# A change to a kernel

A Trainium2 kernel in Tile for eight cores. Each change is traced through the code before it is run; then its result is given, and at the end why.

## The inputs

From the reference program:

~~~python
D_MODEL = 1024
BATCH = 1
SEQ = 512
DEPTH = 1
RET_HEADS = 4
RET_QK_DIM = 128
RET_V_DIM = 256
RET_CHUNK = 128
RET_QK_WIDTH = RET_HEADS * RET_QK_DIM
RET_V_WIDTH = RET_HEADS * RET_V_DIM
ROPE_BASE = 10000.0
SGU_GROUPS = 4
SGU_GROUP_DIM = 256
SGU_CHUNK = 128
SGU_WIDTH = SGU_GROUPS * SGU_GROUP_DIM
IN_WIDTHS = (RET_QK_WIDTH, RET_QK_WIDTH, RET_V_WIDTH, RET_V_WIDTH, SGU_WIDTH, SGU_WIDTH, D_MODEL, D_MODEL)
IN_WIDTH = 7168
IN_SPLITS = (512, 1024, 2048, 3072, 4096, 5120, 6144)
PEER_HEADS = 8
PEER_N_KEYS = 128
PEER_N_EXPERTS = PEER_N_KEYS * PEER_N_KEYS
PEER_KEY_DIM = 256
PEER_HALF = PEER_KEY_DIM // 2
PEER_TOPK = 16
PEER_TOKEN_BLOCK = 128
N_MOD = 6
EPS = 1e-6
kernel_name = "hybrid_retention_sgu_peer_block"
_first_inputs = setup_float32
_narrow_inputs = setup_float32
~~~

The reference program's inputs, by name, type and shape, before any split over the cores:

~~~text
x: bfloat16 [1, 512, 1024]
c: bfloat16 [1, 1024]
w_ada: bfloat16 [1, 1024, 6144]
b_ada: bfloat16 [1, 6144]
norm1_g: bfloat16 [1, 1024]
w_in: bfloat16 [1, 1024, 7168]
ret_gn_g: bfloat16 [1, 1024]
sgu_ln_g: bfloat16 [1, 1024]
sgu_ln_b: bfloat16 [1, 1024]
sgu_w: bfloat16 [1, 4, 128, 128]
sgu_b: bfloat16 [1, 4, 128]
w_ret_out: bfloat16 [1, 1024, 1024]
w_sgu_out: bfloat16 [1, 1024, 1024]
w_out: bfloat16 [1, 1024, 1024]
norm2_g: bfloat16 [1, 1024]
peer_w_q: bfloat16 [1, 1024, 2048]
peer_sub_keys: bfloat16 [1, 8, 2, 128, 128]
peer_u: bfloat16 [1, 16384, 1024]
peer_v: bfloat16 [1, 16384, 1024]
final_g: bfloat16 [1024]
~~~

## The kernel

This version passes the check below.

~~~python
import math
import ml_dtypes
import numpy as np
import concourse.bass as bass
from concourse import mybir
F32 = mybir.dt.float32
BF = mybir.dt.bfloat16
U32 = mybir.dt.uint32
U16 = mybir.dt.uint16
AF = mybir.ActivationFunctionType
OP = mybir.AluOpType
AX = mybir.AxisListType
ALL = [list(range(8))]
EPS = 1e-6
NEG = -3.0e38
def input_shard_spec():
    e8 = ("core_a", "core_b", "hbm")
    e4 = ("core_a", "core_b")
    return {
        "ret_gn_g": (None, e8),
        "sgu_ln_g": (None, e8),
        "sgu_ln_b": (None, e8),
        "sgu_w": (None, e4, None, None),
        "sgu_b": (None, e4, None),
        "peer_w_q": (None, None, e8),
        "peer_sub_keys": (None, e8, None, None, None),
        "peer_u": (None, e8, None),
        "peer_v": (None, e8, None),
    }
def _tables():
    bf = ml_dtypes.bfloat16
    t = {}
    t["id_f"] = np.eye(128, dtype=np.float32)
    pos = np.arange(512, dtype=np.float32)
    inv = (10000.0 ** (-np.arange(64, dtype=np.float32) * 2.0 / 128)).astype(np.float32)
    ang = pos[:, None] * inv[None, :]
    cs = np.stack([np.cos(ang), np.sin(ang)], 1).astype(np.float32)
    t["rot"] = np.ascontiguousarray(cs.reshape(4, 128, 2, 64).transpose(1, 2, 0, 3))
    gam = 1.0 - 2.0 ** (-5.0 - np.arange(4, dtype=np.float64))
    j = np.arange(128)[:, None]
    t["tri"] = (np.arange(128)[None, :] >= j).astype(np.float32)
    gp = np.stack([gam[r // 2] ** (pos - 256) for r in range(8)])
    gt = np.stack([gp * 128 ** -0.5, 1.0 / gp], 1).reshape(8, 2, 4, 128)
    t["gam"] = np.ascontiguousarray(gt.transpose(0, 3, 1, 2).reshape(8, 128, 8)).astype(np.float32)
    t["cb"] = np.ascontiguousarray(np.stack(
        [np.eye(128), np.tril(np.ones((128, 128))), np.tile(np.arange(128.0)[None], (128, 1))], 1
    )).astype(np.float32).astype(bf)
    sel = np.zeros((128, 8, 128), np.float32)
    for R in range(8):
        for tt in range(16):
            for b in range(8):
                sel[R * 16 + tt, b, tt * 8 + b] = 1.0
    t["sel"] = sel.astype(bf)
    m = np.arange(128)
    t["same"] = (m[:, None] // 8 == m[None, :] // 8).astype(np.float32) / 1024.0
    t["blk"] = (np.arange(8)[:, None] == m[None, :] % 8).astype(np.float32)
    return t
GROUPS = [(0, 1, 16), (1, 2, 8), (2, 3, 5), (3, 4, 4), (4, 5, 3), (5, 8, 2), (8, 16, 1)]
NC_ = 50
def kernel(tc, ins, outs):
    nc = tc.nc
    V, S, T, P, D = nc.vector, nc.scalar, nc.tensor, nc.gpsimd, nc.sync
    out = outs[0]
    tabs = {k: nc.inline_tensor(v, name="tab_" + k) for k, v in _tables().items()}
    def tt(o, a, b, op, eng=None):
        return (eng or V).tensor_tensor(out=o, in0=a, in1=b, op=op)
    def ts(o, a, s1, s2, op0, op1=None, eng=None):
        if op1 is None:
            return (eng or V).tensor_scalar(out=o, in0=a, scalar1=s1, scalar2=None, op0=op0)
        return (eng or V).tensor_scalar(out=o, in0=a, scalar1=s1, scalar2=s2, op0=op0, op1=op1)
    def act(o, i, f, **kw):
        return S.activation(out=o, in_=i, func=f, **kw)
    def mm(o, l, r, start, stop):
        return T.matmul(o, l, r, start=start, stop=stop)
    def coll(o, i, pre=None, post=None, **kw):
        with tc.collective(replica_groups=ALL, shared_outs=[o], sems=1) as cc:
            (recv,) = cc.sems
            if pre:
                pre()
            inc = cc.remote_dma_broadcast_einops(o, i, remote_sem=recv, **kw)
            if post:
                post()
            cc.wait_inc(recv, inc, acquire=[o])
    with (
        tc.sbuf_pool(name="cst", bufs=1) as cp,
        tc.sbuf_pool(name="big", bufs=1) as bp,
        tc.psum_pool(name="ps", bufs=4) as pp,
        nc.allow_non_contiguous_dma(reason="small strided vectors"),
        tc.manual_schedule(engines=None),
    ):
        cur = {}
        def at(region, name, shape, dt):
            size = int(np.prod(shape[1:])) * mybir.dt.size(dt)
            size = (size + 31) // 32 * 32
            base, end = REG[region]
            off = cur.get(region, base)
            cur[region] = off + size
            assert off + size <= end, (region, name, off + size, end)
            return bp.tile(shape, dt, name=name, offset=off)
        K = 1024
        REG = {
            "ut": (0, 32 * K),
            "p1": (32 * K, 100 * K),
            "w3": (100 * K, 148 * K),
            "px": (32 * K, 50 * K),
            "v": (32 * K, 64 * K),
            "p4": (64 * K, 84 * K),
            "rx": (148 * K, 156 * K),
            "tk": (64 * K, 70 * K),
            "fc": (96 * K, 100 * K),
            "hA": (84 * K, 92 * K),
            "ql": (92 * K, 96 * K),
        }
        def ct(name, shape, dt):
            return cp.tile(shape, dt, name=name)
        def ps(shape, dt=F32, tag="ps", bufs=None, name="pst"):
            if tag in ("pg", "pu"):
                bufs = 2
            return pp.tile(shape, dt, name=name, tag=tag, bufs=bufs)
        cT = ct("cT", [128, 8], BF)
        D.dma_start(out=cT[:], in_=ins["c"][0].rearrange("(p k) -> p k", k=8))
        x = at("p1", "x", [128, 4, 1024], BF)
        xv = ins["x"][0].rearrange("(c p) d -> p c d", p=128)
        wada1 = at("p1", "wada1", [128, 8, 256], BF)
        wa = ins["w_ada"][0].rearrange("(p k) n -> p k n", k=8)
        cb = ct("cb", [128, 3, 128], BF)
        D.dma_start(out=x[:, 0, :], in_=xv[:, 0, :])
        D.dma_start(out=cb[:], in_=tabs["cb"][:, :, :])
        D.dma_start(out=x[:, 1, :], in_=xv[:, 1, :])
        idb, tril, iota = cb[:, 0, :], cb[:, 1, :], cb[:, 2, :]
        pid = D.partition_id()
        for z in range(2):
            D.dma_start(out=wada1[:, 4 * z:4 * z + 4], in_=wa[:, 4 * z:4 * z + 4, bass.ds(pid * 256, 256)])
        bada = ct("bada", [1, 768], BF)
        D.dma_start(out=bada[:, 0:256], in_=ins["b_ada"][:, bass.ds(pid * 256, 256)])
        D.dma_start(out=x[:, 2, :], in_=xv[:, 2, :])
        D.dma_start(out=x[:, 3, :], in_=xv[:, 3, :])
        grow = ct("grow", [16, 128], BF)
        for z, key in enumerate(("norm1_g", "norm2_g")):
            D.dma_start(out=grow[8 * z:8 * z + 8, :], in_=ins[key][0].rearrange("(k p) -> k p", p=128))
        junk = at("p1", "junk", [128, 2, 1024], BF)
        diag = at("p1", "diag", [128, 4, 2, 128], BF)
        w1 = at("p1", "w1", [128, 8, 512], BF)
        wi = ins["w_in"][0].rearrange("(k p) n -> p k n", p=128)
        hd = pid // 2
        def load_w1(s, off):
            D.dma_start(out=w1[:, :, s * 128:(s + 1) * 128], in_=wi[:, :, bass.ds(off, 128)])
        load_w1(0, pid * 128 + 4096)
        tri = ct("tri", [128, 128], F32)
        gmt = ct("gmt", [128, 2, 4], F32)
        gng = ct("gng", [128, 1], BF)
        lng = ct("lng", [128, 128], BF)
        lnb = ct("lnb", [128, 128], BF)
        ws = ct("ws", [128, 128], BF)
        bs = ct("bs", [1, 128], BF)
        D.dma_start(out=lng[:], in_=ins["sgu_ln_g"][:, :].to_broadcast([128, 128]))
        D.dma_start(out=lnb[:], in_=ins["sgu_ln_b"][:, :].to_broadcast([128, 128]))
        D.dma_start(out=tri[:], in_=tabs["tri"][:, :])
        rot = at("p1", "rot", [128, 2, 4, 64], F32)
        w2 = at("p1", "w2", [128, 8, 512], BF)
        xl = ct("xl", [64, 1024], BF)
        wada2 = at("p1", "wada2", [128, 8, 384], BF)
        wada3 = ct("wada3", [128, 8, 128], BF)
        def loads_p1():
            load_w1(1, pid * 128 + 1024)
            D.dma_start(out=gng[:], in_=ins["ret_gn_g"].rearrange("o p -> p o"))
            load_w1(2, hd * 128)
            D.dma_start(out=gmt[:].rearrange("p a i -> p (a i)"), in_=tabs["gam"][bass.ds(pid, 1)].rearrange("o p n -> (o p) n"))
            load_w1(3, hd * 128 + 512)
            D.dma_start(out=rot[:], in_=tabs["rot"][:, :, :, :])
            D.dma_start(out=bs[:], in_=ins["sgu_b"][0])
            D.dma_start(out=w2[:, :, 0:128], in_=wi[:, :, bass.ds(pid * 128 + 3072, 128)])
            D.dma_start(out=bada[:, 256:640], in_=ins["b_ada"][:, bass.ds(pid * 384 + 2048, 384)])
            for z in range(2):
                D.dma_start(out=w2[:, 4 * z:4 * z + 4, 256:512], in_=wi[:, 4 * z:4 * z + 4, bass.ds(pid * 256 + 5120, 256)])
            D.dma_start(out=bada[:, 640:768], in_=ins["b_ada"][:, bass.ds(pid * 128 + 5120, 128)])
            D.dma_start(out=w2[:, :, 128:256], in_=wi[:, :, bass.ds(pid * 128 + 2048, 128)])
            D.dma_start(out=ws[:], in_=ins["sgu_w"][0, 0])
            for z in range(4):
                D.dma_start(out=wada2[:, 2 * z:2 * z + 2], in_=wa[:, 2 * z:2 * z + 2, bass.ds(pid * 384 + 2048, 384)])
            load_w("wsg", "w_sgu_out", 1)
        w3 = {}
        for nm, key in (("wsg", "w_sgu_out"), ("wr", "w_ret_out"), ("wo", "w_out")):
            w3[nm] = at("w3", nm, [128, 8, 1024], BF)
        wsg, wr, wo = w3["wsg"], w3["wr"], w3["wo"]
        UT = at("ut", "UT", [128, 16, 8, 128], BF)
        upv = ins["peer_u"][0].rearrange("(t p) (k d) -> p t k d", p=128, k=8)
        vpv = ins["peer_v"][0].rearrange("(t p) d -> p t d", p=128)
        ukeys = ct("ukeys", [128, 2, 128], BF)
        wq = ct("wq", [128, 8, 256], BF)
        idf = ct("idf", [128, 128], F32)
        sel = ct("sel", [128, 8, 128], BF)
        same = ct("same", [128, 128], F32)
        blk = ct("blk", [8, 128], F32)
        fgr = ct("fgr", [8, 128], BF)
        def load_w(nm, key, parts, ks=range(8)):
            src = ins[key][0].rearrange("(k p) n -> p k n", p=128)
            h = 128 // parts
            for k in ks:
                for z in range(parts):
                    D.dma_start(out=w3[nm][z * h:z * h + h, k, :], in_=src[z * h:z * h + h, k, :])
        def loads_w3():
            load_w("wr", "w_ret_out", 1, range(5))
            D.dma_start(out=xl[:], in_=ins["x"][0][bass.ds(pid * 64, 64), :])
        def loads_u():
            load_w("wo", "w_out", 1)
            D.dma_start(out=wq[:], in_=ins["peer_w_q"][0].rearrange("(k p) n -> p k n", p=128))
            D.dma_start(out=ukeys[:], in_=ins["peer_sub_keys"][0, 0].rearrange("h n c -> n h c"))
            D.dma_start(out=idf[:], in_=tabs["id_f"][:, :])
            D.dma_start(out=blk[:], in_=tabs["blk"][:, :])
            D.dma_start(out=fgr[:], in_=ins["final_g"].rearrange("(b n) -> b n", n=128))
            for t in range(6):
                D.dma_start(out=UT[:, t], in_=upv[:, t])
        def loads_v(Vt):
            for t in range(6, 12):
                D.dma_start(out=UT[:, t], in_=upv[:, t])
            D.dma_start(out=wada3[:], in_=wa[:, :, bass.ds(pid * 128 + 5120, 128)])
            for t in range(12, 16):
                D.dma_start(out=UT[:, t], in_=upv[:, t])
            for t in range(16):
                D.dma_start(out=Vt[:, t, :], in_=vpv[:, t, :])
            D.dma_start(out=sel[:], in_=tabs["sel"][:, :, :])
            D.dma_start(out=same[:], in_=tabs["same"][:, :])
        ut_next = [0]
        def u_tiles(n, engs, both=False):
            for z in range(n):
                t = ut_next[0]
                if t >= 16:
                    return
                ut_next[0] += 1
                pu = ps([128, 8, 128], BF, tag="pg" if both and t % 2 else "pu", name="put")
                for k in range(8):
                    T.transpose(pu[:, k, :], UT[:, t, k, :], idb)
                if engs[z % len(engs)] is V:
                    V.tensor_copy(UT[:, t], pu[:])
                else:
                    act(UT[:, t], pu[:], AF.Copy)
        epst = ct("epst", [128, 1], F32)
        V.memset(epst[:], EPS)
        onesb = ct("onesb", [128, 128], BF)
        V.memset(onesb[:], 1.0)
        o256 = ct("o256", [128, 128], BF)
        V.memset(o256[:], 1.0 / 256)
        o1024 = ct("o1024", [128, 128], BF)
        V.memset(o1024[:], 1.0 / 1024)
        wsrc = ct("wsrc", [128, 512], BF)
        V.memset(wsrc[:], 0.0)
        def warm(n):
            pd = ps([128, 512], name="pd")
            for _ in range(n):
                mm(pd[:], wsrc[:, 0:128], wsrc[:], True, True)
        def rsqrt_newton(dst, src, sh, name):
            xx = ct(name + "_x", sh, F32)
            y = ct(name + "_y", sh, F32)
            a = ct(name + "_a", sh, F32)
            ts(xx[:], src, EPS, None, OP.add)
            yield
            ts(y[:].bitcast(U32), xx[:].bitcast(U32), 1, None, OP.logical_shift_right)
            yield
            ts(y[:].bitcast(U32), y[:].bitcast(U32), -1.0, float(0x5F3759DF), OP.mult, OP.add)
            yield
            for it in range(2):
                tt(a[:], xx[:], y[:], OP.mult)
                yield
                V.scalar_tensor_tensor(out=a[:], in0=a[:], scalar=-0.5, in1=y[:], op0=OP.mult, op1=OP.mult)
                yield
                V.scalar_tensor_tensor(out=(dst if it == 1 else y[:]), in0=a[:], scalar=1.5, in1=y[:],
                                       op0=OP.add, op1=OP.mult)
                yield
        def run(*gens):
            gens = list(gens)
            while gens:
                for g in list(gens):
                    if next(g, "end") == "end":
                        gens.remove(g)
        def lnexp_table():
            return S.preload_act_table_set("natural_log_exp_and_others")
        def lnexp(dst, src, bias, scale=1.0):
            act(dst, src, AF.Ln, bias=bias, scale=scale)
            act(dst, dst, AF.Exp, scale=-0.5)
        lnexp_table()
        csg = ct("csg", [128, 8], F32)
        act(csg[:], cT[:], AF.Exp, scale=-1.0)
        ca = ct("ca", [128, 8], F32)
        ts(csg[:], csg[:], 1.0, None, OP.add)
        V.reciprocal(out=csg[:], in_=csg[:])
        tt(ca[:], csg[:], cT[:], OP.mult)
        chl = ct("chl", [128, 8, 2], BF)
        V.tensor_copy(chl[:, :, 0], ca[:])
        tt(chl[:, :, 1], ca[:], chl[:, :, 0], OP.subtract)
        one0 = ct("one0", [1, 2], BF)
        V.memset(one0[:], 0.0)
        V.memset(one0[:, 0:1], 1.0)
        def mod_part(w, nb, boff, name, tag="ps"):
            pm = ps([128, nb, 2], name="pm" + name, tag=tag)
            for b in range(nb):
                for k in range(8):
                    mm(pm[:, b, :], w[:, k, b * 128:(b + 1) * 128], chl[:, k, :], k == 0, False)
                mm(pm[:, b, :], bada[:, boff + b * 128:boff + (b + 1) * 128], one0[:], False, True)
            return pm
        warm(9)
        ssq = ct("ssq", [128, 2, 4], F32)
        rst = ct("rst", [128, 4], F32)
        ngT = ct("ngT", [128, 16], F32)
        mine1 = ct("mine1", [128, 2], F32)
        hT = at("p1", "hT", [128, 8, 512], BF)
        allm = ct("allm", [128, 8, 2], F32)
        m1 = allm[:].rearrange("p r f -> p (r f)")
        s1 = m1[:, 0:8]
        a1 = ct("a1", [128, 8], F32)
        pxs = {}
        def row_sq(i):
            act(junk[:, 0, 0:512], x[:, i, 0:512], AF.Square, accum_out=ssq[:, 0, i:i + 1])
            V.scalar_tensor_tensor(out=junk[:, 1, 0:512], in0=x[:, i, 512:1024], scalar=1.0 / 1024, in1=x[:, i, 512:1024],
                                   op0=OP.mult, op1=OP.mult, accum_out=ssq[:, 1, i:i + 1])
        tot = ct("tot", [128, 4], F32)
        def row_rst(i):
            V.scalar_tensor_tensor(out=tot[:, i:i + 1], in0=ssq[:, 0, i:i + 1], scalar=1.0 / 1024, in1=ssq[:, 1, i:i + 1],
                                   op0=OP.mult, op1=OP.add)
            lnexp(rst[:, i:i + 1], tot[:, i:i + 1], epst[:])
        def row_diag(i):
            ts(diag[:, i, 0, :], idb, rst[:, i:i + 1], None, OP.mult)
            V.scalar_tensor_tensor(out=diag[:, i, 1, :], in0=idb, scalar=rst[:, i:i + 1], in1=diag[:, i, 0, :],
                                   op0=OP.mult, op1=OP.subtract)
        def x_chunk(i):
            h = i // 2
            if i % 2 == 0:
                for kp in range(4):
                    tag = "ps" if h == 0 else ("pg" if kp < 2 else "pu")
                    pxs[h, kp] = ps([128, 2, 256], name="px%d" % (4 * h + kp), tag=tag)
            o = 128 * (i % 2)
            for k in range(8):
                for z in range(2):
                    mm(pxs[h, k // 2][:, k % 2, o:o + 128], x[:, i, k * 128:(k + 1) * 128], diag[:, i, z, :],
                       z == 0, z == 1)
        def h_half(h):
            for k in range(8):
                o, i_ = hT[:, k, 256 * h:256 * h + 256], pxs[h, k // 2][:, k % 2, :]
                if k // 2 % 2 == 0:
                    act(o, i_, AF.Identity, scale=a1[:, k:k + 1], bias=s1[:, k:k + 1])
                else:
                    ts(o, i_, a1[:, k:k + 1], s1[:, k:k + 1], OP.mult, OP.add)
        row_sq(0)
        row_rst(0)
        row_sq(1)
        row_diag(0)
        row_rst(1)
        row_diag(1)
        x_chunk(0)
        row_sq(2)
        pm1 = mod_part(wada1, 2, 0, "1", tag="pu")
        V.tensor_reduce(out=mine1[:], in_=pm1[:], axis=AX.X, op=OP.add)
        coll(allm[:], mine1[:], pre=lambda: P.tensor_copy(w1[0:1, 0, 128:130], mine1[0:1, :]), repeat="R p f -> S p R f")
        loads_p1()
        x_chunk(1)
        row_rst(2)
        row_sq(3)
        row_diag(2)
        row_rst(3)
        row_diag(3)
        pgr = ps([128, 16], BF, name="pgr", tag="pu")
        T.transpose(pgr[:], grow[:], cb[0:16, 0, 0:16])
        V.tensor_copy(ngT[:], pgr[:])
        x_chunk(2)
        x_chunk(3)
        V.scalar_tensor_tensor(out=a1[:], in0=m1[:, 8:16], scalar=1.0, in1=ngT[:, 0:8], op0=OP.add, op1=OP.mult)
        h_half(0)
        h_half(1)
        gsv = at("p1", "gsv", [128, 4, 128], F32)
        stm = ct("stm", [128, 24], F32)
        st = stm[:].rearrange("p (a b) -> p a b", a=4)
        vb = at("p1", "vb", [128, 4, 128], BF)
        ra = at("p1", "ra", [128, 2, 2, 2, 64], F32)
        rb = at("p1", "rb", [128, 2, 2, 2, 64], F32)
        qk = at("p1", "qk", [128, 4, 2, 2, 64], BF)
        qs = at("p1", "qs", [128, 2, 256], F32)
        stA = ct("stA", [128, 8, 24], F32)
        for i in range(4):
            pj = ps([128, 256], name="pj")
            for k in range(8):
                mm(pj[:], hT[:, k, i * 128:(i + 1) * 128], w1[:, k, 0:256], k == 0, k == 7)
            act(gsv[:, i, :], pj[:, 0:128], AF.Gelu)
            act(vb[:, i, :], pj[:, 128:256], AF.Copy)
            V.bn_stats(out=st[:, i, :], in_=gsv[:, i, :])
        coll(stA[:], stm[:], repeat="R p f -> S p R f")
        loads_w3()
        for i in range(4):
            pj = ps([128, 256], name="pj")
            for k in range(8):
                mm(pj[:], hT[:, k, i * 128:(i + 1) * 128], w1[:, k, 256:512], k == 0, k == 7)
            z = i % 2
            for a in range(2):
                act(qs[:, z, a * 128:a * 128 + 128], pj[:, a * 128:a * 128 + 128], AF.Copy, scale=gmt[:, a, i:i + 1])
            pq = qs[:, z].rearrange("p (a h f) -> p (a h) f", a=2, h=2)
            for (dst, c) in ((ra, 0), (rb, 1)):
                tt(dst[:, z].rearrange("p a h f -> p (a h) f"), pq,
                   rot[:, c, i, :].unsqueeze(1).to_broadcast([128, 4, 64]), OP.mult)
            tt(qk[:, i, :, 0, :], ra[:, z, :, 0, :], rb[:, z, :, 1, :], OP.subtract)
            tt(qk[:, i, :, 1, :], ra[:, z, :, 1, :], rb[:, z, :, 0, :], OP.add)
        def colproj(off, name):
            pj = ps([128, 512], name=name)
            for k in range(8):
                mm(pj[:], w2[:, k, off:off + 128], hT[:, k, :], k == 0, k == 7)
            return pj
        gu = at("p1", "gu", [128, 512], F32)
        pu_ = colproj(0, "pu_")
        act(gu[:], pu_[:], AF.Gelu)
        qkT = at("p1", "qkT", [128, 2, 512], BF)
        pt = ps([128, 2, 512], BF, name="pt", tag="pg")
        for a in (1, 0):
            for i in range(4):
                T.transpose(pt[:, a, i * 128:(i + 1) * 128],
                            qk[:, i, a].rearrange("p h f -> p (h f)"), idb)
            V.tensor_copy(qkT[:, a, :], pt[:, a, :])
        sg = at("px", "sg", [128, 512], F32)
        gxa = at("px", "gxa", [128, 8, 2, 64], BF)
        gxb = at("px", "gxb", [128, 8, 3, 64], BF)
        def s8(ap):
            return ap.rearrange("p (s t) -> p s t", s=8)
        def gate_proj(b):
            pgt = colproj(256 + b * 128, "pgt")
            act(gxb[:, :, 1 + b, :], s8(pgt[:]), AF.Sigmoid)
        gate_proj(0)
        wsm = ct("wsm", [128, 128], BF)
        tt(wsm[:], ws[:], tril, OP.mult)
        mv = ct("mv", [128, 4, 2], F32)
        rs = ct("rs", [128, 4], F32)
        vn = at("px", "vn", [128, 4, 128], F32)
        vnb = at("px", "vnb", [128, 4, 128], BF)
        for i in range(4):
            V.bn_aggr(out=mv[:, i, :], in_=stA[:, :, i * 6:(i + 1) * 6])
        newton = rsqrt_newton(rs[:], mv[:, :, 1], [128, 4], "rns")
        for i in range(4):
            next(newton, None)
            V.scalar_tensor_tensor(out=vn[:, i, :], in0=gsv[:, i, :], scalar=mv[:, i, 0:1], in1=lng[:],
                                   op0=OP.subtract, op1=OP.mult)
        AT = at("px", "AT", [128, 4, 512], BF)
        pas = []
        for j in range(4):
            n = 512 - 128 * j
            pa = ps([128, 512], name="pa", tag="pg" if j % 2 == 0 else "pu")
            mm(pa[:, 0:n], qkT[:, 1, j * 128:(j + 1) * 128], qkT[:, 0, j * 128:512], True, True)
            pas.append(pa)
        pw = ps([128, 128], BF, name="pw")
        wsT = ct("wsT", [128, 128], BF)
        T.transpose(pw[:], wsm[:], idb)
        for j in range(4):
            n = 512 - 128 * j
            next(newton, None)
            tt(AT[:, j, 0:128], pas[j][:, 0:128], tri[:], OP.mult)
            if j < 3:
                act(AT[:, j, 128:n], pas[j][:, 128:n], AF.Copy)
        V.tensor_copy(wsT[:], pw[:])
        run(newton)
        for i in range(4):
            V.scalar_tensor_tensor(out=vnb[:, i, :], in0=vn[:, i, :], scalar=rs[:, i:i + 1], in1=lnb[:],
                                   op0=OP.mult, op1=OP.add)
        pg = colproj(128, "pg")
        py = ps([128, 512], name="py")
        for j in range(4):
            n = 512 - 128 * j
            mm(py[:, j * 128:512], vb[:, j, :], AT[:, j, 0:n], j == 0, j == 3)
        act(sg[:], pg[:], AF.Sigmoid)
        act(gxa[:, :, 1, :], s8(py[:]), AF.Copy)
        pz = ps([128, 512], name="pz")
        for i in range(4):
            mm(pz[:, i * 128:(i + 1) * 128], vnb[:, i, :], wsT[:], True, False)
            mm(pz[:, i * 128:(i + 1) * 128], onesb[0:1, :], bs[:], False, True)
        tt(gxa[:, :, 0, :], s8(pz[:]), s8(gu[:]), OP.mult)
        V.scalar_tensor_tensor(out=gxb[:, :, 0, :], in0=s8(pg[:]), scalar=gng[:, 0:1], in1=s8(sg[:]),
                               op0=OP.mult, op1=OP.mult)
        GrA = at("rx", "GrA", [128, 8, 2, 64], BF)
        GrB = at("rx", "GrB", [128, 8, 3, 64], BF)
        m2c = ct("m2c", [128, 8, 3], F32)
        with tc.collective(replica_groups=ALL, shared_outs=[GrA[:], GrB[:], m2c[:]], sems=3) as cc:
            P.tensor_copy(wr[0:1, 5, 0:2], gxa[0:1, 0, :, 0])
            load_w("wr", "w_ret_out", 1, range(5, 8))
            inc_a = cc.remote_dma_broadcast_einops(
                GrA[:].rearrange("p r a t -> p r (a t)"), gxa[:].rearrange("p s a t -> p s (a t)"),
                remote_sem=cc.sems[0], rearrange="R p S f -> S p R f")
            cc.wait_inc(cc.sems[0], inc_a, acquire=[GrA[:]])
            gate_proj(1)
            lnexp_table()
            pm2 = mod_part(wada2, 3, 256, "2")
            mine2 = ct("mine2", [128, 3], F32)
            V.tensor_reduce(out=mine2[:], in_=pm2[:], axis=AX.X, op=OP.add)
            P.tensor_copy(wo[0:1, 0, 0:3], gxb[0:1, 0, :, 0])
            loads_u()
            inc_b = cc.remote_dma_broadcast_einops(
                GrB[:].rearrange("p r a t -> p r (a t)"), gxb[:].rearrange("p s a t -> p s (a t)"),
                remote_sem=cc.sems[1], rearrange="R p S f -> S p R f")
            inc_m = cc.remote_dma_broadcast_einops(m2c[:], mine2[:], remote_sem=cc.sems[2], repeat="R p f -> S p R f")
            cc.wait_inc(cc.sems[1], inc_b, acquire=[GrB[:]])
            cc.wait_inc(cc.sems[2], inc_m, acquire=[m2c[:]])
        m2 = m2c[:].rearrange("p r f -> p (r f)")
        g1, s2 = m2[:, 0:8], m2[:, 8:16]
        a2 = ct("a2", [128, 8], F32)
        Zr = GrA[:, :, 0, :]
        Yr = GrA[:, :, 1, :]
        pxl = ps([128, 8, 64], BF, name="pxl", tag="pu")
        for k in range(8):
            T.transpose(pxl[:, k, :], xl[:, k * 128:(k + 1) * 128], cb[0:64, 0, 0:64])
        xlT = ct("xlT", [128, 8, 64], F32)
        def w8(name, dt=F32):
            return at("p4", name, [128, 8, 64], dt)
        def b64(ap):
            return ap.unsqueeze(2).to_broadcast([128, 8, 64])
        def local_mm(w, rhs, name, z):
            po = ps([128, 4, 64], name=name)
            for n in range(4):
                for k in range(8):
                    mm(po[:, n, :], w[:, k, (4 * z + n) * 128:(4 * z + n + 1) * 128], rhs[:, k, :], k == 0, k == 7)
            return po
        def gated(dst, po, r0):
            tt(dst.rearrange("p (r a) t -> p r a t", a=2), po[:].rearrange("p (r a) t -> p r a t", a=2),
               GrB[:, r0:r0 + 2, 1:3, :], OP.mult)
        pmu = ps([128, 4, 64], name="pmu", tag="pg")
        Yv = Yr.rearrange("p (h z) t -> p h z t", z=2)
        for z in range(2):
            mm(pmu[:], o256[:], Yv[:, :, z, :], z == 0, z == 1)
        yc = w8("yc")
        ycv = yc[:].rearrange("p (h z) t -> p h z t", z=2)
        for z in range(2):
            tt(ycv[:, :, z, :], Yv[:, :, z, :], pmu[:], OP.subtract)
        ysq = w8("ysq", BF)
        act(ysq[:], yc[:], AF.Square)
        pB = [local_mm(wsg, Zr, "pB", 0)]
        pvr = ps([128, 4, 64], name="pvr", tag="pg")
        ysv = ysq[:].rearrange("p (h z) t -> p h z t", z=2)
        for z in range(2):
            mm(pvr[:], o256[:], ysv[:, :, z, :], z == 0, z == 1)
        pB.append(local_mm(wsg, Zr, "pB", 1))
        rv = ct("rv", [128, 4, 64], F32)
        lnexp(rv[:], pvr[:], epst[:])
        zg = w8("zg")
        V.tensor_copy(xlT[:], pxl[:])
        tt(zg[:], yc[:], GrB[:, :, 0, :], OP.mult)
        za = w8("za", BF)
        zav = za[:].rearrange("p (h z) t -> p h z t", z=2)
        zgv = zg[:].rearrange("p (h z) t -> p h z t", z=2)
        for z in range(2):
            tt(zav[:, :, z, :], zgv[:, :, z, :], rv[:], OP.mult)
        t1 = w8("t1")
        t2 = w8("t2")
        mg = w8("mg", BF)
        hv = (slice(0, 4), slice(4, 8))
        for z in range(2):
            gated(t2[:, hv[z]], pB[z], 4 + 2 * z)
        for z in range(2):
            gated(t1[:, hv[z]], local_mm(wr, za, "pA", z), 2 * z)
            tt(mg[:, hv[z]], t1[:, hv[z]], t2[:, hv[z]], OP.add)
        x1 = ct("x1", [128, 8, 64], F32)
        xsq = w8("xsq", BF)
        h2 = w8("h2")
        pn = ps([128, 64], name="pn", tag="pu")
        V.scalar_tensor_tensor(out=a2[:], in0=m2[:, 16:24], scalar=1.0, in1=ngT[:, 8:16], op0=OP.add, op1=OP.mult)
        pO = [ps([128, 4, 64], name="pO") for z in range(2)]
        for k in range(8):
            for n in range(8):
                mm(pO[n // 4][:, n % 4, :], wo[:, k, n * 128:(n + 1) * 128], mg[:, k, :], k == 0 and n % 4 == 0, k == 7 and n % 4 == 3)
        for z in range(2):
            tt(x1[:, hv[z]], pO[z][:], g1[:, hv[z]].unsqueeze(2).to_broadcast([128, 4, 64]), OP.mult)
        for z in range(2):
            tt(x1[:, hv[z]], x1[:, hv[z]], xlT[:, hv[z]], OP.add)
            act(xsq[:, hv[z]], x1[:, hv[z]], AF.Square)
        for z in range(2):
            tt(h2[:, hv[z]], x1[:, hv[z]], a2[:, hv[z]].unsqueeze(2).to_broadcast([128, 4, 64]), OP.mult)
        for k in range(8):
            mm(pn[:], o1024[:], xsq[:, k, :], k == 0, k == 7)
        r2 = ct("r2", [128, 64], F32)
        lnexp(r2[:], pn[:], epst[:])
        h2b = [ct("h2b%d" % z, [128, 4, 64], BF) for z in range(2)]
        for z in range(2):
            tt(h2[:, hv[z]], h2[:, hv[z]], r2[:].unsqueeze(1).to_broadcast([128, 4, 64]), OP.mult)
            tt(h2b[z][:], h2[:, hv[z]], s2[:, hv[z]].unsqueeze(2).to_broadcast([128, 4, 64]), OP.add)
        hA = [at("hA", "hA%d" % z, [128, 8, 256], BF) for z in range(2)]
        with tc.collective(replica_groups=ALL, shared_outs=[hA[0][:], hA[1][:]], sems=2) as cc:
            incs = [cc.remote_dma_broadcast_einops(hA[z][:], h2b[z][:].rearrange("p k t -> p (k t)"),
                                                   remote_sem=cc.sems[z], repeat="R p f -> S p R f")
                    for z in range(2)]
            P.tensor_copy(UT[0:1, 6, 0, 0:4], h2b[1][0:1, 0, 0:4])
            for z in range(2):
                cc.wait_inc(cc.sems[z], incs[z], acquire=[hA[z][:]])
        hAk = [hA[k // 4][:].rearrange("p r (k t) -> p r k t", k=4)[:, :, k % 4, :] for k in range(8)]
        pk = ps([128, 2, 128], BF, name="pk")
        for h in range(2):
            T.transpose(pk[:, h, :], ukeys[:, h, :], idb)
        keyT = ct("keyT", [128, 2, 128], BF)
        V.tensor_copy(keyT[:], pk[:])
        x1p = bp.tile([128, 64, 8], F32, name="x1p", offset=156 * K)
        x1q = at("fc", "x1q", [128, 4, 128], F32)
        g2c = ct("g2c", [128, 8], F32)
        gf = ct("gf", [8, 2, 128], F32)
        gfb = at("fc", "gfb", [128, 2, 128], F32)
        def const_a():
            px1 = ps([128, 4, 128], name="px1")
            for p in range(4):
                T.transpose(px1[:, p, :], x1p[:, 16 * p:16 * p + 16, :].rearrange("p t k -> p (t k)"), idf[:])
            act(x1q[:], px1[:], AF.Copy)
        def const_b():
            pm3 = mod_part(wada3, 1, 640, "3")
            mine3 = ct("mine3", [128, 1], F32)
            V.tensor_reduce(out=mine3[:], in_=pm3[:], axis=AX.X, op=OP.add)
            coll(g2c[:], mine3[:], repeat="R p f -> S p (R f)")
        def const_c():
            pgt2 = ps([8, 128], name="pgt2", tag="pu")
            T.transpose(pgt2[:], g2c[:], idf[:])
            V.tensor_copy(gf[:, 0], pgt2[:])
            V.tensor_copy(gf[:, 1], fgr[:])
        def const_d():
            pbl = ps([128, 2, 128], name="pbl", tag="pu")
            mm(pbl[:], blk[:], gf[:], True, True)
            V.tensor_copy(gfb[:], pbl[:])
        u_tiles(5, [S, V], True)
        qhl = []
        pqs = [ps([128, 512], name="pqq") for h in range(2)]
        for kz in range(2):
            for h in range(2):
                for k in range(4 * kz, 4 * kz + 4):
                    mm(pqs[h][:].rearrange("p (r t) -> p r t", r=8), wq[:, k, h * 128:(h + 1) * 128], hAk[k],
                       k == 0, k == 7)
        for h in range(2):
            qh = at("ql", "qh%d" % h, [128, 512], BF)
            ql = at("ql", "ql%d" % h, [128, 512], BF)
            act(qh[:], pqs[h][:], AF.Copy)
            tt(ql[:], pqs[h][:], qh[:], OP.subtract)
            qhl.append((qh, ql))
        psc = []
        u_tiles(1, [S])
        def scores(h):
            qh, ql = qhl[h]
            sc = ps([128, 4, 128], name="sc", tag="pg")
            for i in range(4):
                mm(sc[:, i, :], qh[:, i * 128:(i + 1) * 128], keyT[:, h, :], True, False)
                mm(sc[:, i, :], ql[:, i * 128:(i + 1) * 128], keyT[:, h, :], False, True)
            psc.append(sc)
        Vt = at("v", "Vt", [128, 16, 1024], BF)
        loads_v(Vt)
        A = bp.tile([128, 16, 512], BF, name="A", offset=100 * K)
        Av = A[:].rearrange("p e (r t) -> p e r t", r=8)
        def s_tile(e):
            pse = ps([128, 512], name="pse")
            for k in range(8):
                mm(pse[:].rearrange("p (r t) -> p r t", r=8), UT[:, e, k, :], hAk[k], k == 0, k == 7)
            act(A[:, e, :], pse[:], AF.Gelu)
        iotaT = bp.tile([128, 128, 16], BF, name="iotaT", offset=76 * K)
        P.tensor_copy(iotaT[:], iota.unsqueeze(2).to_broadcast([128, 128, 16]))
        P.tensor_copy(x1p[:], x1[:].rearrange("p k t -> p t k"))
        scores(0)
        s_tile(0)
        u_tiles(2, [S])
        scores(1)
        V8 = ct("V8", [128, 2, 4, 16], F32)
        I8 = ct("I8", [128, 2, 4, 16], U32)
        Kf = ct("Kf", [128, 2, 4, 16], F32)
        w_tk = [ct("tkw%d" % z, [128, 128], F32) for z in range(2)]
        def top16i(h, i):
            s_ = psc[h][:, i, :]
            w_ = w_tk[i % 2]
            V.max(out=V8[:, h, i, 0:8], in_=s_)
            yield
            V.max_index(out=I8[:, h, i, 0:8], in_max=V8[:, h, i, 0:8], in_values=s_)
            yield
            V.match_replace(out=w_[:], in_to_replace=V8[:, h, i, 0:8], in_values=s_, imm_value=NEG)
            yield
            V.max(out=V8[:, h, i, 8:16], in_=w_[:])
            yield
            V.max_index(out=I8[:, h, i, 8:16], in_max=V8[:, h, i, 8:16], in_values=w_[:])
            yield
        for h in range(2):
            for i in (0, 2):
                run(top16i(h, i), top16i(h, i + 1))
            ts(Kf[:, h], I8[:, h], float(128 * 256 if h == 0 else 256), None, OP.mult)
        cand = at("tk", "cand", [128, 4, NC_], F32)
        ecand = at("tk", "ecand", [128, 4, NC_], F32)
        off = 0
        for (i0, i1, n) in GROUPS:
            ni = i1 - i0
            for (dst, src, eng) in ((cand, V8, V), (ecand, Kf, P)):
                o = dst[:, :, off:off + ni * n].rearrange("p a (i j) -> p a i j", j=n)
                i_ = src[:, 0, :, i0:i1].unsqueeze(3).to_broadcast([128, 4, ni, n])
                j_ = src[:, 1, :, 0:n].unsqueeze(2).to_broadcast([128, 4, ni, n])
                tt(o, i_, j_, OP.add, eng)
            off += ni * n
        t16 = ct("t16", [128, 4, 16], F32)
        cw = ct("cw", [128, 2, 64], F32)
        def top16(dst, src, z):
            V.max(out=dst[:, 0:8], in_=src)
            yield
            V.match_replace(out=cw[:, z, 0:NC_], in_to_replace=dst[:, 0:8], in_values=src, imm_value=NEG)
            yield
            V.max(out=dst[:, 8:16], in_=cw[:, z, 0:NC_])
            yield
        for i in (0, 2):
            run(top16(t16[:, i, :], cand[:, i, :], 0), top16(t16[:, i + 1, :], cand[:, i + 1, :], 1))
        for e in range(1, 4):
            s_tile(e)
            u_tiles(2 if e < 3 else 1, [S])
        cm = at("tk", "cm", [128, 4, NC_], F32)
        tt(cm[:], cand[:], t16[:, :, 0:1].to_broadcast([128, 4, NC_]), OP.subtract)
        msk = at("tk", "msk", [128, 4, NC_], F32)
        tt(msk[:], cand[:], t16[:, :, 15:16].to_broadcast([128, 4, NC_]), OP.is_ge)
        ex = at("tk", "ex", [128, 4, NC_], F32)
        act(ex[:], cm[:], AF.Exp)
        em = at("tk", "em", [128, 4, NC_], F32)
        tt(em[:], ecand[:], msk[:], OP.mult, P)
        tt(ex[:], ex[:], msk[:], OP.mult)
        Z = ct("Z", [128, 4], F32)
        V.tensor_reduce(out=Z[:], in_=ex[:], axis=AX.X, op=OP.add)
        V.reciprocal(out=Z[:], in_=Z[:])
        wb = at("tk", "wb", [128, 4, NC_], BF)
        tt(wb[:], ex[:], Z[:].unsqueeze(2).to_broadcast([128, 4, NC_]), OP.mult)
        wbits = at("tk", "wbits", [128, 2, 4, NC_], U16)
        ts(wbits[:, 0], wb[:].bitcast(U16), 8, None, OP.logical_shift_right)
        ts(wbits[:, 1], wb[:].bitcast(U16), 255, None, OP.bitwise_and)
        pay = ct("pay", [128, 2, 4, NC_], F32)
        PB = ct("PB", [128, 2, 4, 16], F32)
        for z in range(2):
            tt(pay[:, z], em[:], wbits[:, z], OP.add)
            for i in (0, 2):
                run(top16(PB[:, z, i, :], pay[:, z, i, :], 0), top16(PB[:, z, i + 1, :], pay[:, z, i + 1, :], 1))
        for e in range(4, 7):
            s_tile(e)
            if e == 4:
                const_b()
            u_tiles(1, [S])
        pTs = [ps([16, 512], name="pT%d" % z, tag="pu") for z in range(2)]
        pS = bp.tile([16, 2, 512], F32, name="pS", offset=144 * K)
        for z in range(2):
            for i in range(4):
                T.transpose(pTs[z][:, i * 128:(i + 1) * 128], PB[:, z, i, :], idf[:])
            V.tensor_copy(pS[:, z, :], pTs[z][:])
            if z == 0:
                s_tile(7)
        pR = ct("pR", [128, 2, 64], F32)
        coll(pR[:], pS[:], rearrange="R r a (S t) -> S (R r) a t")
        for e in range(8, 11):
            s_tile(e)
            if e == 8:
                const_a()
        pI = ct("pI", [128, 2, 64], U32)
        V.tensor_copy(pI[:], pR[:])
        k12 = ct("k12", [128, 2, 64], U32)
        ts(k12[:, 0], pI[:, 0], 15, None, OP.logical_shift_right)
        ts(k12[:, 1], pI[:, 0], 8, 127, OP.logical_shift_right, OP.bitwise_and)
        kf = ct("kf", [128, 2, 64], BF)
        V.tensor_copy(kf[:], k12[:])
        wi_ = ct("wi_", [128, 2, 64], U32)
        ts(wi_[:, 0], pI[:, 0], 255, 24, OP.bitwise_and, OP.logical_shift_left)
        ts(wi_[:, 1], pI[:, 1], 255, 16, OP.bitwise_and, OP.logical_shift_left)
        wt = ct("wt", [128, 64], F32)
        tt(wt[:].bitcast(U32), wi_[:, 0], wi_[:, 1], OP.bitwise_or)
        wtb = ct("wtb", [128, 64], BF)
        V.tensor_copy(wtb[:], wt[:])
        Gqs = []
        def bvt(ap):
            return ap.unsqueeze(1).to_broadcast([128, 128, 16])
        def g_piece(p):
            t0 = p * 16
            o1 = bp.tile([128, 128, 16], BF, name="o1_%d" % p, offset=(148 if p % 2 == 0 else 80) * K)
            o2 = bp.tile([128, 128, 16], BF, name="o2_%d" % p, offset=(152 if p % 2 == 0 else 92) * K)
            tt(o2[:], iotaT[:], bvt(kf[:, 1, t0:t0 + 16]), OP.is_equal)
            tt(o1[:], iotaT[:], bvt(kf[:, 0, t0:t0 + 16]), OP.is_equal)
            tt(o1[:], o1[:], bvt(wtb[:, t0:t0 + 16]), OP.mult)
            Gs = bp.tile([128, 8, 16, 16], BF, name="Gs%d" % p, offset=(116 + 4 * p) * K)
            for q in range(4):
                pG = ps([128, 4, 128], name="pG", tag="pg" if q % 2 == 0 else "pu")
                for u in range(4):
                    mm(pG[:, u, :], o2[:, :, q * 4 + u], o1[:, :, q * 4 + u], True, True)
                act(Gs[:, :, :, q * 4:q * 4 + 4].rearrange("p s k t -> p t (s k)"), pG[:], AF.Copy)
            Gq = bp.tile([128, 8, 16, 16], BF, name="Gq%d" % p, offset=(132 + 4 * p) * K)
            coll(Gq[:].rearrange("p r k t -> p r (k t)"), Gs[:].rearrange("p s k t -> p s (k t)"),
                 rearrange="R p S f -> S p R f")
            Gqs.append(Gq)
        g_piece(0)
        s_tile(11)
        g_piece(1)
        s_tile(12)
        s_tile(13)
        g_piece(2)
        s_tile(14)
        g_piece(3)
        s_tile(15)
        lnexp_table()
        outv = out[0].rearrange("(r q t) (b n) -> q (t b) r n", r=8, q=4, n=128)
        Cps, Ors, x2s, fos, frs = [], [], [], [], {}
        def c_piece(p):
            Cp = bp.tile([128, 16, 8, 16], BF, name="Cp%d" % p, offset=(4 * p if p else 70) * K)
            for z in range(2):
                ez = slice(8 * z, 8 * z + 8)
                tt(Cp[:, ez], Av[:, ez, :, p * 16:p * 16 + 16],
                   Gqs[p][:, :, ez, :].rearrange("p r k t -> p k r t"), OP.mult)
            Cps.append(Cp)
        def v_piece(p, hooks):
            po = [ps([128, 512], name="po%d" % z) for z in range(2)]
            for e in range(16):
                for z in range(2):
                    mm(po[z][:], Cps[p][:, e].rearrange("p r t -> p (r t)"), Vt[:, e, z * 512:(z + 1) * 512],
                       e == 0, e == 15)
                if e in hooks:
                    hooks[e]()
            Os = bp.tile([128, 1024], BF, name="Os%d" % p, offset=(24 + 2 * p) * K)
            act(Os[:, 0:512], po[0][:], AF.Copy)
            V.tensor_copy(Os[:, 512:1024], po[1][:])
            Or = bp.tile([128, 1024], BF, name="Or%d" % p, offset=(84 + 2 * p) * K)
            coll(Or[:], Os[:], rearrange="R (S p) n -> S (R p) n")
            Ors.append([Or[:, b * 128:(b + 1) * 128] for b in range(8)])
        def v_last(p, hooks):
            Ors.append([])
            cols = [(0, 512), (512, 256), (768, 256)]
            pos = []
            OsA = bp.tile([128, 768], BF, name="OlA", offset=(24 + 2 * p) * K)
            OrA = bp.tile([128, 768], BF, name="OrlA", offset=(84 + 2 * p) * K)
            OsB = ct("OlB", [128, 256], BF)
            OrB = ct("OrlB", [128, 256], BF)
            def send_a():
                act(OsA[:, 512:768], pos[1][:], AF.Copy)
                coll(OrA[:], OsA[:], rearrange="R (S p) n -> S (R p) n")
                Ors[p] += [OrA[:, b * 128:(b + 1) * 128] for b in range(6)]
            for z, (c0, n) in enumerate(cols):
                po = ps([128, n], name="po%d" % z)
                for e in range(16):
                    mm(po[:], Cps[p][:, e].rearrange("p r t -> p (r t)"), Vt[:, e, c0:c0 + n], e == 0, e == 15)
                    if (z, e) in hooks:
                        hooks[z, e]()
                    if (z, e) == (1, 1):
                        V.tensor_copy(OsA[:, 0:512], pos[0][:])
                    if (z, e) == (2, 1):
                        send_a()
                pos.append(po)
            act(OsB[:], pos[2][:], AF.Copy)
            fr = frs[p - 1]
            coll(OrB[:], OsB[:], post=lambda: P.tensor_copy(fr[0:1, 0, 0:1], fr[0:1, 0, 0:1]),
                 rearrange="R (S p) n -> S (R p) n")
            D.dma_start(out=outv[p - 1], in_=fr[:])
            Ors[p] += [OrB[:, b * 128:(b + 1) * 128] for b in range(2)]
        def f_sum(p):
            Or = Ors[p]
            pf = ps([128, 128], name="pf", tag="pu")
            for b in range(8):
                mm(pf[:], sel[:, b, :], Or[b], b == 0, b == 7)
            x2 = ct("x2_%d" % p, [128, 128], F32)
            tt(x2[:], pf[:], gfb[:, 0, :], OP.mult)
            tt(x2[:], x2[:], x1q[:, p, :], OP.add)
            sj = cp.tile([128, 128], F32, name="sj", bufs=1)
            sa = ct("sa%d" % p, [128, 1], F32)
            V.scalar_tensor_tensor(out=sj[:], in0=x2[:], scalar=1.0, in1=x2[:], op0=OP.mult, op1=OP.mult,
                                   accum_out=sa[:])
            x2s.append((x2, sa))
        def f_out(p):
            fr = bp.tile([128, 8, 128], BF, name="fr%d" % p, offset=(16 + 2 * p) * K)
            coll(fr[:], fos[p][:], repeat="R p f -> S p R f")
            frs[p] = fr
            if p != 2:
                D.dma_start(out=outv[p], in_=fr[:])
        def f_norm(p, send=True):
            x2, sa = x2s[p]
            pss = ps([128, 1], name="pss", tag="pg")
            mm(pss[:], same[:], sa[:], True, True)
            rr = ct("rr%d" % p, [128, 1], F32)
            lnexp(rr[:], pss[:], epst[:])
            fo = ct("fo%d" % p, [128, 128], BF)
            V.scalar_tensor_tensor(out=fo[:], in0=x2[:], scalar=rr[:, 0:1], in1=gfb[:, 1, :],
                                   op0=OP.mult, op1=OP.mult)
            fos.append(fo)
            if send:
                f_out(p)
        c_piece(0)
        c_piece(1)
        for p in range(4):
            hooks = {}
            if p:
                hooks = {5: lambda q=p - 1: f_sum(q), 8: lambda q=p - 1: f_norm(q)}
            if p == 0:
                hooks = {3: lambda: c_piece(2), 6: lambda: c_piece(3), 9: const_c, 12: const_d}
            if p < 3:
                v_piece(p, hooks)
        v_last(3, {(0, 10): lambda: f_sum(2), (0, 14): lambda: f_norm(2)})
        f_sum(3)
        f_norm(3)
~~~

## The check

Each version is built for the chip and then run in the instruction-level simulator with its race detector on. The run must end, and the outputs must be finite and agree with the reference within bounds. A version can fail by a data race, a semaphore race, a deadlock, NaN or inf, wrong values, a read of memory that it has not written, or a refusal by the build. The simulator fills memory that was never written with NaN and refuses most reads of bytes that still belong to an earlier tile. Tile gives a tile its slot at its first write; tiles of one tag take their slots in the order in which the code first writes them, while other ready work may be reordered; a deadlock over slots is found when the kernel is built. The race detector takes semaphore waits and drains, with what follows from them, as order. Queue order serves between TensorE's matmuls and transposes, except in the row-tile case below; on another engine it does not order a compute instruction's write after an earlier compute instruction's read, whatever the distance. It also counts as data races, when nothing orders them, two engines on one PSUM bank and 32-partition quadrant, reads included; two matmuls from different row tiles of one tiling mode into one bank and quadrant; and two Pool instructions in which different Q7 cores both read or both write the same 16 partitions, the cores being counted from each operand's start partition. A wait on an engine's compute instruction covers its earlier compute instructions. Most reads of SBUF or PSUM bytes last written under another tensor's name are refused, padding included.

## Change 1, to the kernel above

~~~diff
--- before.py
+++ after.py
@@ -127,13 +127,13 @@
         D.dma_start(out=x[:, 0, :], in_=xv[:, 0, :])
         D.dma_start(out=cb[:], in_=tabs["cb"][:, :, :])
         D.dma_start(out=x[:, 1, :], in_=xv[:, 1, :])
+        D.dma_start(out=x[:, 2, :], in_=xv[:, 2, :])
         idb, tril, iota = cb[:, 0, :], cb[:, 1, :], cb[:, 2, :]
         pid = D.partition_id()
         for z in range(2):
             D.dma_start(out=wada1[:, 4 * z:4 * z + 4], in_=wa[:, 4 * z:4 * z + 4, bass.ds(pid * 256, 256)])
         bada = ct("bada", [1, 768], BF)
         D.dma_start(out=bada[:, 0:256], in_=ins["b_ada"][:, bass.ds(pid * 256, 256)])
-        D.dma_start(out=x[:, 2, :], in_=xv[:, 2, :])
         D.dma_start(out=x[:, 3, :], in_=xv[:, 3, :])
         grow = ct("grow", [16, 128], BF)
         for z, key in enumerate(("norm1_g", "norm2_g")):
@@ -200,19 +200,22 @@
                 for z in range(parts):
                     D.dma_start(out=w3[nm][z * h:z * h + h, k, :], in_=src[z * h:z * h + h, k, :])
         def loads_w3():
-            load_w("wr", "w_ret_out", 1, range(5))
+            load_w("wr", "w_ret_out", 1, range(6))
             D.dma_start(out=xl[:], in_=ins["x"][0][bass.ds(pid * 64, 64), :])
         def loads_u():
-            load_w("wo", "w_out", 1)
+            for z in range(2):
+                for k in range(0, 8, 2):
+                    D.dma_start(out=wo[:, k:k + 2, 512 * z:512 * z + 512],
+                                in_=ins["w_out"][0].rearrange("(k p) n -> p k n", p=128)[:, k:k + 2, 512 * z:512 * z + 512])
             D.dma_start(out=wq[:], in_=ins["peer_w_q"][0].rearrange("(k p) n -> p k n", p=128))
             D.dma_start(out=ukeys[:], in_=ins["peer_sub_keys"][0, 0].rearrange("h n c -> n h c"))
             D.dma_start(out=idf[:], in_=tabs["id_f"][:, :])
             D.dma_start(out=blk[:], in_=tabs["blk"][:, :])
             D.dma_start(out=fgr[:], in_=ins["final_g"].rearrange("(b n) -> b n", n=128))
-            for t in range(6):
+            for t in range(4):
                 D.dma_start(out=UT[:, t], in_=upv[:, t])
         def loads_v(Vt):
-            for t in range(6, 12):
+            for t in range(4, 12):
                 D.dma_start(out=UT[:, t], in_=upv[:, t])
             D.dma_start(out=wada3[:], in_=wa[:, :, bass.ds(pid * 128 + 5120, 128)])
             for t in range(12, 16):
@@ -473,8 +476,8 @@
         GrB = at("rx", "GrB", [128, 8, 3, 64], BF)
         m2c = ct("m2c", [128, 8, 3], F32)
         with tc.collective(replica_groups=ALL, shared_outs=[GrA[:], GrB[:], m2c[:]], sems=3) as cc:
-            P.tensor_copy(wr[0:1, 5, 0:2], gxa[0:1, 0, :, 0])
-            load_w("wr", "w_ret_out", 1, range(5, 8))
+            P.tensor_copy(wr[0:1, 6, 0:2], gxa[0:1, 0, :, 0])
+            load_w("wr", "w_ret_out", 1, range(6, 8))
             inc_a = cc.remote_dma_broadcast_einops(
                 GrA[:].rearrange("p r a t -> p r (a t)"), gxa[:].rearrange("p s a t -> p s (a t)"),
                 remote_sem=cc.sems[0], rearrange="R p S f -> S p R f")
@@ -555,15 +558,15 @@
         pn = ps([128, 64], name="pn", tag="pu")
         V.scalar_tensor_tensor(out=a2[:], in0=m2[:, 16:24], scalar=1.0, in1=ngT[:, 8:16], op0=OP.add, op1=OP.mult)
         pO = [ps([128, 4, 64], name="pO") for z in range(2)]
-        for k in range(8):
-            for n in range(8):
-                mm(pO[n // 4][:, n % 4, :], wo[:, k, n * 128:(n + 1) * 128], mg[:, k, :], k == 0 and n % 4 == 0, k == 7 and n % 4 == 3)
+        for z in range(2):
+            for k in range(8):
+                for n in range(4):
+                    mm(pO[z][:, n, :], wo[:, k, (4 * z + n) * 128:(4 * z + n + 1) * 128], mg[:, k, :],
+                       k == 0 and n == 0, k == 7 and n == 3)
         for z in range(2):
             tt(x1[:, hv[z]], pO[z][:], g1[:, hv[z]].unsqueeze(2).to_broadcast([128, 4, 64]), OP.mult)
-        for z in range(2):
             tt(x1[:, hv[z]], x1[:, hv[z]], xlT[:, hv[z]], OP.add)
             act(xsq[:, hv[z]], x1[:, hv[z]], AF.Square)
-        for z in range(2):
             tt(h2[:, hv[z]], x1[:, hv[z]], a2[:, hv[z]].unsqueeze(2).to_broadcast([128, 4, 64]), OP.mult)
         for k in range(8):
             mm(pn[:], o1024[:], xsq[:, k, :], k == 0, k == 7)
@@ -578,7 +581,7 @@
             incs = [cc.remote_dma_broadcast_einops(hA[z][:], h2b[z][:].rearrange("p k t -> p (k t)"),
                                                    remote_sem=cc.sems[z], repeat="R p f -> S p R f")
                     for z in range(2)]
-            P.tensor_copy(UT[0:1, 6, 0, 0:4], h2b[1][0:1, 0, 0:4])
+            P.tensor_copy(UT[0:1, 4, 0, 0:4], h2b[1][0:1, 0, 0:4])
             for z in range(2):
                 cc.wait_inc(cc.sems[z], incs[z], acquire=[hA[z][:]])
         hAk = [hA[k // 4][:].rearrange("p r (k t) -> p r k t", k=4)[:, :, k % 4, :] for k in range(8)]
@@ -611,7 +614,9 @@
             pbl = ps([128, 2, 128], name="pbl", tag="pu")
             mm(pbl[:], blk[:], gf[:], True, True)
             V.tensor_copy(gfb[:], pbl[:])
-        u_tiles(5, [S, V], True)
+        Vt = at("v", "Vt", [128, 16, 1024], BF)
+        loads_v(Vt)
+        u_tiles(4, [S, V], True)
         qhl = []
         pqs = [ps([128, 512], name="pqq") for h in range(2)]
         for kz in range(2):
@@ -626,7 +631,7 @@
             tt(ql[:], pqs[h][:], qh[:], OP.subtract)
             qhl.append((qh, ql))
         psc = []
-        u_tiles(1, [S])
+        u_tiles(2, [S])
         def scores(h):
             qh, ql = qhl[h]
             sc = ps([128, 4, 128], name="sc", tag="pg")
@@ -634,8 +639,6 @@
                 mm(sc[:, i, :], qh[:, i * 128:(i + 1) * 128], keyT[:, h, :], True, False)
                 mm(sc[:, i, :], ql[:, i * 128:(i + 1) * 128], keyT[:, h, :], False, True)
             psc.append(sc)
-        Vt = at("v", "Vt", [128, 16, 1024], BF)
-        loads_v(Vt)
         A = bp.tile([128, 16, 512], BF, name="A", offset=100 * K)
         Av = A[:].rearrange("p e (r t) -> p e r t", r=8)
         def s_tile(e):
~~~

### Trace

1. The diff, hunk by hunk.
 - The load of `x[:, 2, :]` moves ahead of the `wada1` and `bada` loads. Region p1, SP queue.
 - `loads_w3` loads `wr` for k 0..5 instead of 0..4.
 - `loads_u` loads `wo` with eight column-half DMAs of two k each, and `UT` for t 0..3 instead of 0..5.
 - `loads_v` starts `UT` at t=4 instead of 6.
 - The Pool copy into `wr` and the held load move from k=5 to k=6.
 - The `pO` matmuls run z outermost, and three z loops after them merge into one (PSUM tag "ps", tiles `x1`, `xsq`, `h2`).
 - The Pool copy into `UT` moves from t=6 to t=4.
 - `Vt` and `loads_v(Vt)` move ahead of the first `u_tiles`, whose count goes from 5 to 4; the next goes from 1 to 2.

2. The x load. `xv` and `x` are both defined above the new line, and the load needs no `pid`. Each of chunks 0..3 is still loaded once, and the first reader of chunk 2 is `row_sq(2)`, much later. Nothing else writes `x[:, 2, :]`, so the move only changes arrival time.

3. Is every k of `wr` loaded once, with the Pool copy ahead of the load that covers it? `range(6)` gives 0..5 and `range(6, 8)` gives 6, 7: eight rows. The copy writes `wr[0:1, 6, 0:2]` from `gxa[0:1, 0, :, 0]`, which has two elements, as the destination has. `gxa` plane 1 is written by the `py` Copy and plane 0 by the `pz` product, both above. The copy comes before the k=6 DMA in the code; it is a write followed by an overlapping write, which Tile makes a wait of SP on Pool. Had the copy stayed at k=5 it would have corrupted a loaded row, but it moved with the range. The values read by `local_mm(wr, ...)` are the weights.

4. The `wo` load. First trip z=0, k=0: `wo[:, 0:2, 0:512]`. A middle trip z=0, k=6: `wo[:, 6:8, 0:512]`. Last trip z=1, k=6: `wo[:, 6:8, 512:1024]`. The union is all 8 × 1024 columns, with no overlap. The source `(k p) n -> p k n` is indexed by the same k and columns, so the elements agree. On the SBUF side dim 0 is the 128 partitions, and the later steps, 1024 and 1 elements, stay within a row of 8192 elements; that satisfies the Trainium skill's SBUF rule on partitions coming from dim 0. Runs are 1 KiB, so the descriptor count per engine is small. The Pool copy into `wo[0:1, 0, 0:3]` lies wholly under the first DMA, which overwrites it afterwards.

5. The `pO` accumulation. Could the new order lose a partial sum? For z=0 the first matmul is k=0, n=0 with start true. The Trainium skill on PSUM says that `first_mm` clears the bits of the whole 2 KiB bank on the written quadrants. Output M is 128, so all four quadrants are cleared. Next, n=1, 2, 3 at k=0 have start false; they find clear bits on columns 64..255 and overwrite. From k=1 to k=7 every write adds. Stop falls on k=7, n=3, the last.
 For z=1 the start clears the bank of `pO[1]`. Two live PSUM tiles have separate banks, so z=0 sums keep their data. The weight column is `(4*z+n)*128`: 0 at the start, 512 at z=1, n=0, 896 at the end, matching block n of the old loop. Contraction over k still uses `mg[:, k, :]`. Values agree.

6. PSUM slots there. Tag "ps" has 4 buffers: `pB`, `pB`, `pA`, `pA`, then `pO`, `pO`. The `pO` tiles take the slots of the two `pB` tiles, which the `gated(t2...)` reads free before `mg` is made. First writes are `pO[0]` then `pO[1]`, creation order. While VectorE reads `pO[0]`, TensorE may write `pO[1]`: different banks, so the bank rule is not touched.

7. The merged loop. For z=0, VectorE writes `x1[:, 0:4]`, adds `xlT` in place, ScalarE squares it, and VectorE writes `h2[:, 0:4]`. The two engines only read `x1[:, 0:4]` at that point. The z=1 trip writes `x1[:, 4:8]`, disjoint from what ScalarE may still be reading. `a2` is written ahead of the matmuls; `xlT` by `V.tensor_copy(xlT[:], pxl[:])`. The `pn` matmuls need both halves of `xsq` and follow the loop. No read came ahead of its writer.

8. `UT` coverage. `loads_u` covers 0..3; `loads_v` covers 4..11 and 12..15. Sixteen tiles, each once. Pool writes `UT[0:1, 4, 0, 0:4]` before `loads_v` loads t=4, so the row is restored, and no earlier load of t=4 remains to be damaged.

9. Does `loads_v` now overwrite transposed tiles, or does a transpose meet an unloaded one? `loads_v` precedes every `u_tiles`. Those calls take 4, then 2 (t=4, 5), then 2 (6, 7), then 2, 2, 1 (8..12), then 1, 1, 1 (13..15): 16 in total. Tile t=4 is loaded in the code before its transpose, and no load follows a transpose of the same t. Had `loads_v` stayed in its old place, t=4 would have been transposed before its load; the move closes that. `s_tile(0)` still follows six transposed tiles.

10. Tags in `u_tiles`. With `both`, t=0..3 take pu, pg, pu, pg; then t=4 and 5 take pu, since `both` is false. The earlier code gave t=4 even, hence pu, so the sequence per tag is unchanged. t=4 reuses t=0's pu slot, evacuated by ScalarE early in its queue. TensorE now does the `pqq` matmuls first; those use tag "ps" and need `wq` and `hAk`, nothing from t=4. No cycle forms. The `sc` tiles on pg come after t=1 and t=3 are evacuated by VectorE.

11. `Vt` at 32 to 64 KiB. Which tiles did it cover? From p1: `x`, `wada1`, `junk`, `diag`, `w1`, `rot` and part of `w2`; from px: `sg`, `gxa`, `gxb`, `vn`, `vnb`, `AT`. All readers, the `gxa` and `gxb` broadcasts and `colproj` among them, precede the `hA` collective. The code between the new place and the old touches none of those bytes: `qh` and `ql` sit at 92 to 96 KiB, `hA` at 84 to 92 KiB. So the early writes wait only on accesses already issued.

12. SP queue order. Between the two positions no other `D.dma_start` stands, so only t=4 and t=5 shift within the stream. The t=4 DMA waits for the Pool copy, which needs `h2b[1]`; that depends on `wo` and earlier loads, all ahead on SP. `wada3`, `sel` and `same` arrive before `const_b`, `f_sum` and `f_norm` as code order requires. No wait points backwards.

13. Weighing. The loads, counts and slots agree everywhere traced. The riskiest new access is the transpose of `UT[:, 4]`, whose load left `loads_u`; `for t in range(4, 12)`, now issued ahead of `u_tiles(4, [S, V], True)`, closes it. The forecast is a pass.

Verdict before the run: it passes the check (chance of passing: 94 in 100).

### Result

The version passed the check.

## Why change 1 passed

A near version produced NaN or inf:

~~~text
concourse.bass_interp.WorkerFailure: Worker process crashed during simulation: 1 (exit code 1), 2 (exit code 1), 3 (exit code 1), 4 (exit code 1), 5 (exit code 1), 6 (exit code 1), 7 (exit code 1), 8 (exit code 1)
Worker 1 raised bass_rust.NonfiniteError: put_1033 has 131068 nan elements, 99.9969482421875%
(The other workers' errors are in this exception's `raised`, and on stderr.)
~~~

From that version to this one:

~~~diff
--- before.py
+++ after.py
@@ -615,4 +615,6 @@
             mm(pbl[:], blk[:], gf[:], True, True)
             V.tensor_copy(gfb[:], pbl[:])
+        Vt = at("v", "Vt", [128, 16, 1024], BF)
+        loads_v(Vt)
         u_tiles(4, [S, V], True)
         qhl = []
@@ -638,6 +640,4 @@
                 mm(sc[:, i, :], ql[:, i * 128:(i + 1) * 128], keyT[:, h, :], False, True)
             psc.append(sc)
-        Vt = at("v", "Vt", [128, 16, 1024], BF)
-        loads_v(Vt)
         A = bp.tile([128, 16, 512], BF, name="A", offset=100 * K)
         Av = A[:].rearrange("p e (r t) -> p e r t", r=8)
~~~

The weak place is the supply of `UT` tiles. `loads_u` now fills only t = 0..3, but six tiles are transposed before the old place of `loads_v`: `u_tiles(4, [S, V], True)` takes 0..3 and `u_tiles(2, [S])` takes 4 and 5. Tile orders a read after the writes that precede it in the code; it cannot wait for a load traced later. This version puts `loads_v(Vt)`, with `for t in range(4, 12)`, ahead of both calls, so each transpose finds its load. In the starting kernel `for t in range(6)` covered the same six tiles, so the later place of `loads_v` was harmless there.

The near version keeps the old place. Its message fits t = 4 exactly: a `put` tile has 128 × 8 × 128 = 131072 elements and 131068 are NaN. The four finite ones are those that `P.tensor_copy(UT[0:1, 4, 0, 0:4], h2b[1][0:1, 0, 0:4])` had written; the rest of `UT[:, 4]` was never written, and the simulator fills such memory with NaN. The rule comes from the check's text together with the printed code. In this version the same copy is harmless, because the t = 4 load follows it and overwrites the four elements.

On a chip. No chip run of this version is shown, and a pass in the simulator leaves that open.

The trace in hindsight. The forecast was right. Step 9 decided it: it counted 4, then 2, tiles from `u_tiles` and said that with `loads_v` in its old place "t=4 would have been transposed before its load", which the near run shows. Step 8's point, that the t = 4 load restores the four elements Pool writes, also holds. No step that carries the forecast is false, but step 12 is inexact where it says that only t=4 and t=5 "shift within the stream": no SP load stands between the end of `loads_u` and `loads_v`, so these two keep their place between t = 3 and t = 6 and only come to stand behind the Pool copy, while the loads of `x[:, 2, :]` and of `wr` at k = 5 do move. The pass settles, for the simulator, the slot order of step 10 and the early reuse of 32 to 64 KiB by `Vt` in step 11.

To carry over. When tiles move from an early group of loads to a later one, count how many the code consumes before the later group is issued. A small write that only holds a load back does not initialise the tile.
